# A change to a kernel

A Trainium2 kernel in raw Bass. Each change is traced through the code before it is run; then its result is given, and at the end why.

## The inputs

From the reference program:

~~~python
D_MODEL = 1024
BATCH = 1
SEQ = 256
DEPTH = 2
ROPE_THETA = 500000.0
NORM_EPS = 1e-6
LN_EPS = 1e-5
Q_BLOCK = 128
N_EVEN = (DEPTH + 1) // 2
N_ODD = DEPTH // 2
A_WIDTH = D_MODEL // 2
A_QK_DIM = 64
A_HEADS = A_WIDTH // (2 * A_QK_DIM)
A_V_DIM = 2 * A_QK_DIM
A_ROT = A_QK_DIM // 4
B_WIDTH = D_MODEL // 2
B_GROUPS = 4
B_GROUP_CH = B_WIDTH // B_GROUPS
B_CHUNK = 128
EVEN_IN = 3 * A_WIDTH + 2 * B_WIDTH
C_WIDTH = D_MODEL // 2
C_WINDOWS = (2, 4, 8, 16)
C_GROUPS = len(C_WINDOWS)
C_GROUP_CH = C_WIDTH // C_GROUPS
D_HEADS = 8
D_NOPE = 64
D_ROPE = 32
D_V = 64
D_Q_RANK = 384
D_KV_RANK = 256
D_WIDTH = D_HEADS * D_V
ODD_IN = C_WIDTH + D_Q_RANK + D_KV_RANK + D_ROPE
FFN_DENSE = 2816
N_EXPERTS = 8
TOP_K = 2
FFN_EXPERT = 3584
kernel_name = "hybrid_diffattn_sgu_pool_mla_moe"
~~~

The reference program's inputs, by name, type and shape:

~~~text
x: float32 [1, 256, 1024]
norm_mix_even: float32 [1, 1024]
w_in_even: float32 [1, 1024, 2560]
lam_q1: float32 [1, 64]
lam_k1: float32 [1, 64]
lam_q2: float32 [1, 64]
lam_k2: float32 [1, 64]
subln_g: float32 [1, 128]
sgu_ln_g: float32 [1, 512]
sgu_ln_b: float32 [1, 512]
sgu_w: float32 [1, 4, 128, 128]
sgu_b: float32 [1, 4, 128]
w_out_even: float32 [1, 1024, 1024]
norm_ffn_even: float32 [1, 1024]
ffn_wg: float32 [1, 1024, 2816]
ffn_wu: float32 [1, 1024, 2816]
ffn_wd: float32 [1, 2816, 1024]
norm_mix_odd: float32 [1, 1024]
w_in_odd: float32 [1, 1024, 1184]
pool_w: float32 [1, 4, 128, 128]
pool_scale: float32 [1, 512]
q_norm_g: float32 [1, 384]
w_uq: float32 [1, 384, 768]
kv_norm_g: float32 [1, 256]
w_ukv: float32 [1, 256, 1024]
w_out_odd: float32 [1, 1024, 1024]
norm_ffn_odd: float32 [1, 1024]
router: float32 [1, 1024, 8]
moe_wg: float32 [1, 8, 1024, 3584]
moe_wu: float32 [1, 8, 1024, 3584]
moe_wd: float32 [1, 8, 3584, 1024]
final_norm: float32 [1024]
~~~

## The kernel

This version passes the check below. Parts that the changes do not touch are left out, as marked.

~~~python
import math
from contextlib import ExitStack
import numpy as np
import concourse.bass as bass
from concourse import mybir
F32 = mybir.dt.float32
F32R = mybir.dt.float32r
I32 = mybir.dt.int32
ALU = mybir.AluOpType
ACT = mybir.ActivationFunctionType
AX = mybir.AxisListType
P = 128
D = 1024
S = 256
T = S // P
# ... lines 16 to 25 left out
NE, FE = 8, 3584
FB = FE // 512
SLOTS = P
EXTRA = 2 * S // (SLOTS + 1)
ITEMS = NE + EXTRA
# ... lines 31 to 70 left out
def trunk(nc, A, consts_d, bands_d, out):
    units, groups = [], {}
    def add(name, src, shape, quantum):
# ... lines 74 to 76 left out
    def add_out(name, w):
        rows = w[512 * (name == "oe"):512 * (name == "oe") + 512, :].rearrange("(c p) n -> p c n", p=P)
# ... lines 79 to 90 left out
    def add_down(f):
        w = widths[f]
        rows = A["ffn_wd"][0][512 * f:512 * f + w, :].rearrange("(c p) n -> p c n", p=P)
# ... lines 94 to 116 left out
    Q1 = units[-1].first + units[-1].quanta
    quanta = [(u, k) for u, unit in enumerate(units) for k in range(unit.quanta)]
    RING1, RING2, NQ = 4, 7, 4
    ORDER = []
    for f in range(FB):
        ORDER += [("gate", f), ("up", f)]
        if f:
            ORDER.append(("down", f - 1))
# ... lines 125 to 132 stand in the diff
    for name, k in (("mix_even", 4), ("sgu_w", 1), ("qk_a", 8), ("mixed", 2), ("p0_a", 1), ("ob", 2),
                    ("p1_a", 2), ("oa", 2), ("ffn", 4), ("rrow", 1), ("mix_odd", 4), ("cq", 2), ("ckv", 1), ("qk_d", 8),
                    ("pooled", 4), ("p0_d", 2), ("poolout", 4), ("p1_d", 4), ("od", 2), ("router", 4), ("prefix", 1)):
        fills[name] = n
# ... lines 137 to 147 left out
    with ExitStack() as ctx:
        def sbuf(name, shape, dt=F32, on=ctx):
            return on.enter_context(nc.sbuf_tensor(name, [P] + list(shape), dt))
        def sem(name):
            return ctx.enter_context(nc.semaphore(name))
# ... lines 153 to 159 left out
        gate_of = sbuf("gate_of", [T, ITEMS])
        active = ctx.enter_context(nc.sbuf_tensor("active", [1, ITEMS + 1], I32))
        expert = ctx.enter_context(nc.sbuf_tensor("expert", [1, ITEMS], I32))
        xn = sbuf("xn", [T, D])
# ... lines 164 to 167 left out
        tokens = sbuf("tokens", [T, D])
        xg_rows = sbuf("xg_rows", [D])
        y_hi = sbuf("y_hi", [D], F32R)
        gain = sbuf("gain", [D])
        gcol = sbuf("gcol", [40])
        rw = sbuf("rw", [KC, NE])
# ... lines 174 to 180 stand in the diff
        kT = sbuf("kT", [MAPS, S], on=even)
        e = sbuf("e", [MAPS, S], on=even)
        eT = sbuf("eT", [T, MAPS, P], on=even)
# ... lines 184 to 220 left out
        gate = sbuf("gate", [T, NE], on=route)
        gtmp = sbuf("gtmp", [T, NE], on=route)
        place = sbuf("place", [T, NE], on=route)
        over = sbuf("over", [4, NE], on=route)
        wts = sbuf("wts", [T, 4], on=route)
        rows = sbuf("rows", [T, ITEMS], on=route)
        valid = sbuf("valid", [T, ITEMS], on=route)
# ... lines 228 to 230 left out
        hT_hi = sbuf("hT_hi", [2, 4, P], F32R)
        hT_lo = sbuf("hT_lo", [2, 4, P], F32R)
        y_lo = sbuf("y_lo", [D], F32R)
        pick = sbuf("pick", [T, SLOTS])
        pickT = sbuf("pickT", [S], F32R)
# ... lines 236 to 241 stand in the diff
        pooledT = qf[:, :, :, :].rearrange("p t m d -> p (t m d)")[:, 0:4 * S].rearrange("p (g s) -> p g s", g=4)
        qf_junk = qf[:, :, :, :].rearrange("p t m d -> p t (m d)")
        ps = ctx.enter_context(nc.psum_tensor("ps", [P, 8, 512], F32))
        flat = ps[:, :, :].rearrange("p b n -> p (b n)")
        xs = nc.dram_tensor("xs", (ITEMS + 1, P, D), F32, kind="Internal").ap()
        def st(name, k=0, n=None):
            at, w = dict(SSQ=(0, 8), MS=(8, 8), ROOT=(16, 8), NEGMAX=(24, 8), ESUM=(32, 8), MAX=(40, 8), EINV=(48, 8),
                         SUM=(56, 2), NEGMU=(58, 2), VSQ=(60, 2), LDOT=(62, 2), LEXP=(64, 2), NLAM=(66, 1), TMP=(67, 1),
                         JUNK=(68, 1), MARK=(69, 1), LEFT=(70, 1), NEGMAX1=(72, 8), ESUM1=(80, 8),
                         EINV1=(88, 8), RSTD=(96, 2), LNBIAS=(98, 2), RSTDQK=(100, 4),
                         SUBC=(104, 1), TABLE=(105, 1))[name]
            return stats[:, at + k:at + k + (w if n is None else n)]
# ... lines 254 to 256 left out
        ident = con("ident")
        def slot(s):
            return ring_a[:, s] if s < RING1 else ring_b[:, s - RING1]
        ident_in, const_in, x_in, lead_gain_in, grow_in, gain_in, even_in, bands_in, odd_in, rw_in = map(sem, (
            "ident_in", "const_in", "x_in", "lead_gain_in", "grow_in", "gain_in", "even_in", "bands_in", "odd_in", "rw_in"))
        loaded = [sem(f"loaded{s}") for s in range(RING2)]
        first_in = [sem(f"first_in{k}") for k in range(units[0].quanta - 1)]
        hi_done, lo_done, q_used = sem("hi_done"), sem("lo_done"), sem("q_used")
        t_ready = [sem("t_ready0"), sem("t_ready1")]
        t_free = [sem("t_free0"), sem("t_free1")]
        t_head, evacuated, kv_first = map(sem, ("t_head", "evacuated", "kv_first"))
        lead_gain_turned, lead_gain_done, gains_turned, gains_done = map(sem, (
            "lead_gain_turned", "lead_gain_done", "gains_turned", "gains_done"))
        ssq_done, ms_done, root_done, rstd_done = map(sem, ("ssq_done", "ms_done", "root_done", "rstd_done"))
        dve_chain = sem("dve_chain")
        lam_dot, lam_exp, roped = sem("lam_dot"), sem("lam_exp"), sem("roped")
        mu_done, vsq_done, ln_ready, ln_step, ln_applied = map(sem, (
            "mu_done", "vsq_done", "ln_ready", "ln_step", "ln_applied"))
        sgu_masked, ob_done, oa_done, od_done = map(sem, ("sgu_masked", "ob_done", "oa_done", "od_done"))
        scored, sc_read, negmax, exped, combined, o_ready = map(sem, (
            "scored", "sc_read", "negmax", "exped", "combined", "o_ready"))
        diag_done, row_done, fgate = sem("diag_done"), sem("row_done"), sem("fgate")
        fsilu, fmul, f_head, f_done, down_added = map(sem, ("fsilu", "fmul", "f_head", "f_done", "down_added"))
        kpe_done = sem("kpe_done")
        h_done = sem("h_done")
        logits_done, top_done, top_exp, sel_done, routed = map(sem, (
            "logits_done", "top_done", "top_exp", "sel_done", "routed"))
        rwg_done = sem("rwg_done")
# ... lines 285 to 296 stand in the diff
        def emptied(k):
            return t_free[k % 2], k // 2 + 1
        def fbank(k):
# ... lines 300 to 302 left out
        def _(sp):
            sp.dma_start(table[:, 0:P], consts_d[:, 0:P]).then_inc(ident_in, 16)
            for t in range(T):
                sp.dma_start(h[:, t, :], A["x"][0].rearrange("(t p) d -> p t d", p=P)[:, t]).then_inc(x_in, 16)
# ... lines 307 to 312 left out
            sp.dma_start(table[:, P:CONSTS], consts_d[:, P:CONSTS]).then_inc(const_in, 16)
            for u, unit in enumerate(units):
                if u == 0:
                    continue
                if u >= RING1:
                    before = units[u - RING1]
                    sp.wait_ge(lo_done, before.first + before.quanta)
                sp.dma_start(slot(u % RING1)[:, 0:unit.size].rearrange("p (c n) -> p c n", c=unit.shape[0]),
                             unit.src).then_inc(loaded[u % RING1], 16)
# ... lines 322 to 326 left out
            def load(j, i, ex, wait=True):
                kind, f = ORDER[j]
                if wait:
                    sp.wait_ge(lo_done, Q1 + QI * i + 4 * (j - RING2 + 1))
                c = 4 if kind == "down" else KC
                sp.dma_start(slot(j % RING2).rearrange("p (c n) -> p c n", c=c), source(kind, f, ex)).then_inc(
                    loaded[j % RING2], 16)
            for j in range(RING2):
                if j < RING1:
                    last = units[U1 - RING1 + j]
                    sp.wait_ge(lo_done, last.first + last.quanta)
                elif j == RING1:
                    sp.wait_ge(h_done, 4)
                load(j, 0, 0, wait=False)
            def load_tokens(n):
# ... lines 342 to 365 stand in the diff
            sp.wait_ge(stored, 16 * T)
        @block.gpsimd
        def _(pool):
# ... lines 369 to 386 left out
            for t in range(T):
                vg = proj[:, t, 2048:2560]
                pool.tensor_scalar(vg, vg, st("ROOT", t, 1), st("LNBIAS", t, 1), ALU.mult, ALU.add).then_inc(ln_step, 1)
# ... lines 390 to 392 left out
                pool.tensor_tensor(vg, vg, gain[:, 512:1024], ALU.add).then_inc(ln_applied, 1)
# ... lines 394 to 402 left out
            pool.dma_start(xs.rearrange("n p d -> p n d"), zeros[:, :].rearrange("p (u d) -> p u d", u=1).to_broadcast(
                [P, ITEMS + 1, D])).then_inc(xs_cleared, 16)
# ... lines 405 to 407 left out
            pool.wait_ge(rows_done, 1)
            for t in range(T):
                for n in range(2):
# ... lines 411 to 416 stand in the diff
            heads_made = [0]
            copy = nc.scalar.activation
            for name in GCOLS:
# ... lines 420 to 423 left out
            def hi_upto(n):
                while split[0] < min(n, Q1):
# ... lines 426 to 432 left out
                    if q >= NQ:
                        act.wait_ge(q_used, q - NQ + 1)
                    copy(w_hi[:, q % NQ, 0:w], slot(u % RING1)[:, k * w:(k + 1) * w], ACT.Copy).then_inc(hi_done, 1)
                    split[0] += 1
            def norm_sums(srcs, junk):
                for c, src in enumerate(srcs):
                    copy(junk[c], src, ACT.Square, accum_out=st("SSQ", c, 1)).then_inc(ssq_done, 1)
            def half_sums(half, tiles=range(T)):
                for t in tiles:
                    cols = slice(512 * half, 512 * half + 512)
                    copy(xn[:, t, cols], h[:, t, cols], ACT.Square,
                         accum_out=st("SSQ", 2 * half + t, 1)).then_inc(ssq_done, 1)
            def root(n, w, at=0):
                act.wait_ge(ms_done, n)
                copy(st("ROOT", at, w), st("MS", at, w), ACT.Sqrt).then_inc(root_done, 1)
# ... lines 448 to 464 left out
            def evac(k, dst, src):
                act.wait_ge(*filled(k))
                copy(dst, src, ACT.Copy).then_inc(t_free[k % 2], 1)
# ... lines 468 to 640 left out
            act.wait_ge(q_used, end("pool"))
# ... lines 642 to 649 left out
            for f in range(4):
# ... lines 651 to 654 left out
                copy(xt_hi[:, f, :], ps[:, 6 + k % 2, 0:256], ACT.Copy, scale=pool_s[:, f:f + 1]).then_inc(t_head, 1)
# ... lines 656 to 679 left out
            copy(wts[:, :, 1:2], wts[:, :, 0:1], ACT.Exp).then_inc(top_exp, 1)
            assert split[0] == Q1
            def expert_head(i, q):
                j, k = q // 4, q % 4
                if k == 0:
                    fills_before = U1 // RING1 if j % RING2 < RING1 else 0
                    act.wait_ge(loaded[j % RING2], 16 * (fills_before + UI // RING2 * i + j // RING2 + 1))
                act.wait_ge(q_used, Q1 + QI * i + q - NQ + 1)
                nc.scalar.activation(w_hi[:, (Q1 + q) % NQ, 0:1024], slot(j % RING2)[:, 1024 * k:1024 * k + 1024],
                                     ACT.Copy).then_inc(hi_done, 1)
            def gathered_heads(n):
# ... lines 691 to 746 stand in the diff
            chain = [0]
            split = [0]
            v = nc.vector
            def link(ins):
                chain[0] += 1
                ins.then_inc(dve_chain, 1)
                dve.wait_ge(dve_chain, chain[0])
            def lo_upto(n):
                while split[0] < min(n, Q1):
# ... lines 756 to 759 left out
                    v.tensor_tensor(w_lo[:, q % NQ, 0:w], slot(u % RING1)[:, k * w:(k + 1) * w],
                                    w_hi[:, q % NQ, 0:w].bitcast(F32), ALU.subtract).then_inc(lo_done, 1)
                    split[0] += 1
            ssq = [0]
            roots = [0]
            heads_seen = [0]
            def mean_eps(w, width, eps=NORM_EPS, src="SSQ"):
                v.tensor_scalar(st("MS", 0, w), st(src, 0, w), 1.0 / width, eps, ALU.mult, ALU.add).then_inc(ms_done, 1)
# ... lines 768 to 771 left out
            def rstd(halves=True):
                ssq[0] += 4 if halves else 2
                dve.wait_ge(ssq_done, ssq[0])
                if halves:
                    link(v.tensor_tensor(st("SSQ", 0, 2), st("SSQ", 0, 2), st("SSQ", 2, 2), ALU.add))
# ... lines 777 to 1084 left out
            v.tensor_tensor(rwg[:, :, :], rw[:, :, :], gcol[:, GCOLS["norm_ffn_odd"]:GCOLS["norm_ffn_odd"] + KC].rearrange(
                "p (c u) -> p c u", u=1).to_broadcast([P, KC, NE]), ALU.mult).then_inc(rwg_done, 1)
# ... lines 1087 to 1095 left out
            for half in range(2):
                cols = slice(512 * half, 512 * half + 512)
# ... lines 1098 to 1118 left out
            link(v.tensor_tensor(flat1, flat1, flat2, ALU.add))
            link(v.reduce_sum(rank[:, :, :], cmp1[:, :, :, :], AX.X))
            v.tensor_scalar(sel[:, :, :], rank[:, :, :], 2.0, None, ALU.is_lt).then_inc(sel_done, 1)
            for half in range(2):
                cols = slice(512 * half, 512 * half + 512)
# ... lines 1124 to 1131 stand in the diff
            dve.wait_ge(*filled(k))
            v.tensor_copy(over[:, 2, :], ps[:, 6 + k % 2, 16:24])
            link(v.tensor_scalar(place[:, :, :], ps[:, 6 + k % 2, 0:T * NE].rearrange("p (t n) -> p t n", t=T), 1.0, None,
                                 ALU.add))
            link(v.tensor_tensor(place[:, :, :], place[:, :, :], sel[:, :, :], ALU.mult))
            link(v.tensor_scalar(slot_of[:, :, 0:NE], place[:, :, :], -1.0, None, ALU.add))
# ... lines 1138 to 1148 left out
            def extras():
# ... lines 1150 to 1153 left out
                v.tensor_scalar(place[:, :, :], slot_of[:, :, 0:NE], -float(SLOTS), None, ALU.add)
                one = cmp2[:, 0, 0:EXTRA, :]
                nth = con("iota8")[:, 0:EXTRA].rearrange("p (x u) -> p x u", u=1).to_broadcast([P, EXTRA, NE])
                link(v.tensor_tensor(one, over[:, 1, :].rearrange("p (u b) -> p u b", u=1).to_broadcast([P, EXTRA, NE]),
                                     nth, ALU.is_equal))
                link(v.tensor_tensor(one, one, o_row.to_broadcast([P, EXTRA, NE]), ALU.mult))
# ... lines 1160 to 1167 stand in the diff
                        row = src[:, t, :].rearrange("p (u b) -> p u b", u=1).to_broadcast([P, EXTRA, NE])
                        ins = v.tensor_tensor(cmp1[:, t, 0:EXTRA, :], row, one, ALU.mult)
                    link(ins)
                    link(v.reduce_sum(dst[:, :, NE:ITEMS], cmp1[:, :, 0:EXTRA, :], AX.X))
                v.memset(st("JUNK"), 0.0).then_inc(routed, 1)
                dve.wait_ge(routed, 1)
            def token_rows():
                slots = slot_of[:, :, 0:ITEMS]
                v.tensor_scalar(valid[:, :, :], slots, 0.0, None, ALU.is_ge)
                link(v.tensor_scalar(rows[:, :, :], slots, float(SLOTS), None, ALU.is_lt))
                link(v.tensor_tensor(valid[:, :, :], valid[:, :, :], rows[:, :, :], ALU.mult))
                nth = con("iota")[:, 0:ITEMS].rearrange("p (u n) -> p u n", u=1).to_broadcast([P, T, ITEMS])
                v.scalar_tensor_tensor(out=rows[:, :, :], in0=nth, scalar=float(SLOTS), in1=slots, op0=ALU.mult, op1=ALU.add)
                used = over[:, 3, 0:EXTRA].rearrange("p (u n) -> p u n", u=1).to_broadcast([P, T, EXTRA])
                link(v.tensor_tensor(valid[:, :, NE:ITEMS], valid[:, :, NE:ITEMS], used, ALU.mult))
                link(v.scalar_tensor_tensor(out=rows[:, :, :], in0=rows[:, :, :], scalar=1.0, in1=valid[:, :, :], op0=ALU.add,
                                            op1=ALU.mult))
                for t in range(T):
                    v.reduce_sum(row_f[:, t, 0:1], rows[:, t, :], AX.X)
                    ins = v.reduce_max(row_f[:, t, 1:2], rows[:, t, :], AX.X)
# ... lines 1188 to 1193 stand in the diff
                v.tensor_tensor(w_lo[:, (Q1 + q) % NQ, 0:1024], slot(j % RING2)[:, 1024 * k:1024 * k + 1024],
                                w_hi[:, (Q1 + q) % NQ, 0:1024].bitcast(F32), ALU.subtract).then_inc(lo_done, 1)
            def choose(n):
                for t in range(T):
                    ins = v.tensor_scalar(pick[:, t, :], con("iota"), slot_of[:, t, bass.ds(n, 1)], None, ALU.is_equal)
                ins.then_inc(picked, 1)
            def gathered_rests(n):
# ... lines 1201 to 1206 stand in the diff
            gates()
# ... lines 1208 to 1270 stand in the diff
            for t in range(T):
                v.scalar_tensor_tensor(out=xn[:, t, :], in0=h[:, t, :], scalar=st("ROOT", t, 1),
                                       in1=gain[:, :], op0=ALU.mult, op1=ALU.mult).then_inc(out_ready, 1)
        @block.tensor
        def _(pe):
# ... lines 1276 to 1278 left out
            def three(out_, a_hi, a_lo, q, c0, c1, first, last):
                pe.matmul(out_, a_hi, w_hi[:, q, c0:c1], start=first, stop=False)
                pe.matmul(out_, a_hi, w_lo[:, q, c0:c1], start=False, stop=False)
                return pe.matmul(out_, a_lo, w_hi[:, q, c0:c1], start=False, stop=last)
# ... lines 1283 to 1289 left out
            def keep_pace(n, bank, w):
                for _ in range(n):
                    pe.matmul(ps[:, bank, 0:w], ident, table[:, 0:w], start=True, stop=True)
# ... lines 1293 to 1325 left out
            def mix_rows(q, c, a_hi, a_lo, banks, first):
# ... lines 1327 to 1330 left out
                ins.then_inc(q_used, 1)
# ... lines 1332 to 1483 left out
            def ffn_up(f, name):
                w, part, base = widths[f], int(name == "up"), 4 if f == 1 else 0
                unit = units[groups[name][f]]
# ... lines 1487 to 1516 left out
            def ffn_down(f):
                pe.wait_ge(f_done, f + 1)
                for n, u in enumerate(groups["down"][f:] if f == LAST else groups["down"][f:f + 1]):
                    unit = units[u]
# ... lines 1521 to 1657 left out
            for c in range(4):
                q = first("oo_mix") + c
                pe.wait_ge(lo_done, q + 1)
# ... lines 1661 to 1708 left out
            pe.matmul(o[:, NE:2 * NE], ones, sel[:, 0, :], start=False, stop=True)
            pe.matmul(o[:, 2 * NE:3 * NE], ones, sel[:, 0, :], start=True, stop=False)
            pe.matmul(o[:, 2 * NE:3 * NE], ones, sel[:, 1, :], start=False, stop=True).then_inc(t_ready[k % 2], 1)
# ... lines 1712 to 1720 stand in the diff
                        ins = pe.transpose(o, xg_rows[:, P * c:P * (c + 1)], ident)
                    else:
                        for t in range(T):
# ... lines 1724 to 1732 stand in the diff
                    pe.wait_ge(lo_done, Q1 + QI * i + q + 1)
                    for c in range(2):
                        kc = 2 * kq + c
# ... lines 1736 to 1795 stand in the diff
       "moe_wg", "moe_wu", "moe_wd", "final_norm"]
def kernel(**inputs):
    import numpy as np
# ... lines 1799 to 1809 left out
~~~

## The check

Each version is built for the chip and then run in the instruction-level simulator with its race detector on. The run must end, and the outputs must be finite and agree with the reference within bounds. A version can fail by a data race, a semaphore race, a deadlock, NaN or inf, wrong values, a read of memory that it has not written, or a refusal by the build. The simulator fills memory that was never written with NaN and refuses most reads of bytes that still belong to an earlier tile. The race detector takes semaphore waits and drains, with what follows from them, as order. Queue order serves between TensorE's matmuls and transposes, except in the row-tile case below; on another engine it does not order a compute instruction's write after an earlier compute instruction's read, whatever the distance. It also counts as data races, when nothing orders them, two engines on one PSUM bank and 32-partition quadrant, reads included; two matmuls from different row tiles of one tiling mode into one bank and quadrant; and two Pool instructions in which different Q7 cores both read or both write the same 16 partitions, the cores being counted from each operand's start partition. A wait on an engine's compute instruction covers its earlier compute instructions. Most reads of SBUF or PSUM bytes last written under another tensor's name are refused, padding included.

## Change 1, to the kernel above

~~~diff
--- before.py
+++ after.py
@@ -125,8 +125,7 @@
     ORDER.append(("down", FB - 1))
     UI = len(ORDER)
     QI = 4 * UI
-    EARLY = 4
-    AHEAD = NQ + EARLY
+    AHEAD = 2 * NQ
     assert UI % RING2 == 0 and QI % NQ == 0 and U1 % RING1 == 0
     pos_of = {o: n for n, o in enumerate(ORDER)}
     fills, n = {}, 0
@@ -174,7 +173,8 @@
         rwg = sbuf("rwg", [KC, NE])
         row_f = sbuf("row_f", [T, 2])
         row_of = ctx.enter_context(nc.sbuf_tensor("row_of", [P, T, 2], I32))
-        sbuf("pad_small", [70])
+        gate_kept = sbuf("gate_kept", [T, 2])
+        sbuf("pad_small", [66])
         even = ExitStack()
         proj = sbuf("proj", [T, 2560], on=even)
         qT = sbuf("qT", [MAPS, S], on=even)
@@ -236,6 +236,7 @@
         ring_b = sbuf("ring_b", [RING2 - RING1, 4096])
         g_act = xn[:, 0, 0:512]
         g_mul = xn[:, 0, 512:1024]
+        y_kept = xn[:, 1, :]
         e_first = xn[:, 0, :].rearrange("p (m k) -> p m k", m=MAPS)
         kf = xn[:, :, 0:768].rearrange("p t (m d) -> p t m d", m=MAPS)
         bands = eT2[:, :, :, :].rearrange("p t m q -> p (t m q)")[:, 0:4 * 384].rearrange("p (g s) -> p g s", g=4)
@@ -285,12 +286,14 @@
         xn_done = sem("xn_done")
         zeroed, xs_cleared, rows_done, xs_in, xg_loaded = map(sem, (
             "zeroed", "xs_cleared", "rows_done", "xs_in", "xg_loaded"))
+        y_out, y_stored, kept_in, kept_added = map(sem, ("y_out", "y_stored", "kept_in", "kept_added"))
         picked, gathered, pickT_ready, pickT_done, xg_head, xg_rest = map(sem, (
             "picked", "gathered", "pickT_ready", "pickT_done", "xg_head", "xg_rest"))
         silu_done, mul_done, hT_ready, hT_head, hT_rest = map(sem, (
             "silu_done", "mul_done", "hT_ready", "hT_head", "hT_rest"))
-        y_head, y_rest, scattered, added = map(sem, ("y_head", "y_rest", "scattered", "added"))
-        experts_done, out_ready, stored = sem("experts_done"), sem("out_ready"), sem("stored")
+        y_head, y_rest, scattered, added, last_added = map(sem, (
+            "y_head", "y_rest", "scattered", "added", "last_added"))
+        out_ready, stored = sem("out_ready"), sem("stored")
         block = ctx.enter_context(nc.Block())
         def filled(k):
             return t_ready[k % 2], k // 2 + 1
@@ -342,24 +345,32 @@
                 sp.wait_ge(xs_in, 16 * 2 * T)
                 sp.wait_ge(gathered, n)
                 sp.dma_start(xg_rows[:, :], xs[n]).then_inc(xg_loaded, 16)
+            def keep_rows(n):
+                sp.wait_ge(y_out, 2 * n + 3)
+                sp.dma_start(xs[n], y_kept).then_inc(y_stored, 16)
             for j in range(RING2, UI):
                 load(j, 0, 0)
                 if j == 10:
                     load_tokens(1)
-            with sp.Fori(1, NE) as i:
+            with sp.Fori(1, NE - 1) as i:
                 for j in range(UI):
                     load(j, i, i)
-                    if j == 10:
+                    if j == 8:
+                        keep_rows(i - 1)
+                    elif j == 10:
                         load_tokens(i + 1)
+            for j in range(UI):
+                load(j, NE - 1, NE - 1)
+                if j == 8:
+                    keep_rows(NE - 2)
             sp.wait_ge(routed, 1)
+            extra_count = sp.value_load(active[0:1, 0:1], min_val=0, max_val=EXTRA)
             with sp.Fori(NE, ITEMS) as i:
-                on = sp.value_load(active[0:1, bass.ds(i, 1)], min_val=0, max_val=1)
-                with sp.If(on > 0):
+                with sp.If(extra_count + NE - i > 0):
                     ex = sp.value_load(expert[0:1, bass.ds(i, 1)], min_val=0, max_val=NE - 1)
+                    load_tokens(i)
                     for j in range(UI):
                         load(j, i, ex)
-                        if j == 10:
-                            load_tokens(i + 1)
             for t in range(T):
                 sp.wait_ge(out_ready, t + 1)
                 sp.dma_start(out[0].rearrange("(t p) d -> p t d", p=P)[:, t], xn[:, t, :]).then_inc(stored, 16)
@@ -411,6 +422,15 @@
                     pool.indirect_dma_start(xs.rearrange("n p d -> (n p) d"),
                                             bass.IndirectOffsetOnAxis(row_of[:, t, n:n + 1], 0), tokens[:, t, :],
                                             None).then_inc(xs_in, 16)
+            pool.wait_ge(xs_in, 16 * 2 * T)
+            pool.wait_ge(gathered, 1)
+            pool.wait_ge(y_stored, 16 * (NE - 1) + 1)
+            for n in range(2):
+                if n:
+                    pool.wait_ge(kept_added, T)
+                for t in range(T):
+                    pool.indirect_dma_start(tokens[:, t, :], None, xs.rearrange("n p d -> (n p) d"),
+                                            bass.IndirectOffsetOnAxis(row_of[:, t, n:n + 1], 0)).then_inc(kept_in, 16)
         @block.scalar
         def _(act):
             split = [0]
@@ -691,56 +711,76 @@
                 act.wait_ge(gathered, n + 1)
                 nc.scalar.activation(xg_hi[:, :, :], ps[:, 0:2, :].rearrange("p b (c s) -> p (b c) s", s=P),
                                      ACT.Copy).then_inc(xg_head, 1)
+            def y_rows(i, half):
+                if half == 0:
+                    act.wait_ge(y_stored, 16 * i + 1)
+                    act.wait_ge(q_used, Q1 + QI * (i + 1))
+                nc.scalar.activation(y_kept[:, 512 * half:512 * half + 512], ps[:, 4 + half, :],
+                                     ACT.Copy).then_inc(y_out, 1)
+            def y_heads(i):
+                act.wait_ge(q_used, Q1 + QI * (i + 1))
+                for half in range(2):
+                    nc.scalar.activation(y_hi[:, 512 * half:512 * half + 512], ps[:, 4 + half, :],
+                                         ACT.Copy).then_inc(y_head, 1)
+            def item_heads(i, start, by_product):
+                done = [start]
+                def heads_upto(n):
+                    while done[0] < n:
+                        expert_head(i, done[0])
+                        done[0] += 1
+                def heads_ahead(unit):
+                    heads_upto(min(4 * (pos_of[unit] + 1) + NQ - 1, QI))
+                def hT_heads(f):
+                    act.wait_ge(hT_ready, FB * i + f + 1)
+                    nc.scalar.activation(hT_hi[:, f % 2], ps[:, 7, :].rearrange("p (c s) -> p c s", c=4),
+                                         ACT.Copy).then_inc(hT_head, 1)
+                for f in range(FB):
+                    if f:
+                        heads_ahead(("gate", f))
+                        hT_heads(f - 1)
+                    heads_ahead(("up", f))
+                    act.wait_ge(q_used, Q1 + QI * i + 4 * (pos_of[("up", f)] + 1))
+                    if f:
+                        act.wait_ge(mul_done, FB * i + f)
+                    nc.scalar.activation(g_act, ps[:, 2 * (f % 2), :], ACT.Silu).then_inc(silu_done, 1)
+                    if by_product and f == 3:
+                        act.wait_ge(pickT_ready, i - NE + 2)
+                        nc.scalar.activation(pickT[:, :], ps[:, 6, 0:S], ACT.Copy).then_inc(pickT_done, 1)
+                heads_ahead(("down", FB - 2))
+                hT_heads(FB - 1)
+                if not by_product:
+                    gathered_heads(i + 1)
+                heads_upto(QI)
+                if not by_product:
+                    heads_upto(QI + NQ)
+                    y_rows(i, 0)
+                    heads_upto(QI + NQ + 1)
+                    y_rows(i, 1)
+                    heads_upto(QI + AHEAD)
             for q in range(NQ - 1):
                 expert_head(0, q)
             gathered_heads(0)
+            copy(st("MARK"), ident[:, 0:1], ACT.Copy).then_inc(y_out, 1)
+            copy(st("LEFT"), ident[:, 0:1], ACT.Copy).then_inc(y_stored, 1)
             for q in range(NQ - 1, AHEAD):
                 expert_head(0, q)
+            with act.Fori(0, NE - 1) as i:
+                item_heads(i, AHEAD, False)
+            item_heads(NE - 1, AHEAD, True)
             act.wait_ge(routed, 1)
-            with act.Fori(0, ITEMS) as i:
-                on = act.value_load(active[0:1, bass.ds(i, 1)], min_val=0, max_val=1)
-                with act.If(on > 0):
-                    done = [AHEAD]
-                    def heads_upto(n):
-                        while done[0] < min(n, QI):
-                            expert_head(i, done[0])
-                            done[0] += 1
-                    def heads_ahead(unit):
-                        heads_upto(4 * (pos_of[unit] + 1) + NQ - 1)
-                    def hT_heads(f):
-                        act.wait_ge(hT_ready, FB * i + f + 1)
-                        nc.scalar.activation(hT_hi[:, f % 2], ps[:, 7, :].rearrange("p (c s) -> p c s", c=4),
-                                             ACT.Copy).then_inc(hT_head, 1)
-                    heads_upto(NQ + EARLY)
-                    act.wait_ge(q_used, Q1 + QI * i + EARLY + 1)
-                    act.wait_ge(pickT_ready, i + 1)
-                    nc.scalar.activation(pickT[:, :], ps[:, 6, 0:S], ACT.Copy).then_inc(pickT_done, 1)
-                    for f in range(FB):
-                        if f:
-                            heads_ahead(("gate", f))
-                            hT_heads(f - 1)
-                        heads_ahead(("up", f))
-                        act.wait_ge(q_used, Q1 + QI * i + 4 * (pos_of[("up", f)] + 1))
-                        if f:
-                            act.wait_ge(mul_done, FB * i + f)
-                        nc.scalar.activation(g_act, ps[:, 2 * (f % 2), :], ACT.Silu).then_inc(silu_done, 1)
-                    heads_ahead(("down", FB - 2))
-                    hT_heads(FB - 1)
-                    gathered_heads(i + 1)
-                    heads_upto(QI)
-                    following = act.value_load(active[0:1, bass.ds(i + 1, 1)], min_val=0, max_val=1)
-                    with act.If(following > 0):
-                        for q in range(NQ - 1):
-                            expert_head(i, QI + q)
-                    act.wait_ge(q_used, Q1 + QI * (i + 1))
-                    for half in range(2):
-                        nc.scalar.activation(y_hi[:, 512 * half:512 * half + 512], ps[:, 4 + half, :],
-                                             ACT.Copy).then_inc(y_head, 1)
-                    with act.If(following > 0):
-                        for q in range(NQ - 1, AHEAD):
-                            expert_head(i, QI + q)
-            act.wait_ge(experts_done, 1)
-            norm_sums([h[:, t, :] for t in range(T)], [xn[:, t, :] for t in range(T)])
+            extra_count = act.value_load(active[0:1, 0:1], min_val=0, max_val=EXTRA)
+            with act.Fori(NE, ITEMS) as i:
+                with act.If(extra_count + NE - i > 0):
+                    y_heads(i - 1)
+                    gathered_heads(i)
+                    item_heads(i, 0, True)
+            copy(st("TABLE"), ident[:, 0:1], ACT.Sqrt)
+            y_heads(extra_count + NE - 1)
+            act.wait_ge(y_stored, 16 * (NE - 1) + 1)
+            for half in range(2):
+                for t in range(T):
+                    act.wait_ge(last_added, T * half + t + 1)
+                    half_sums(half, (t,))
             root(9, 2)
         @block.vector
         def _(dve):
@@ -1124,8 +1164,6 @@
                 ins = v.scalar_tensor_tensor(out=tokens[:, 1, cols], in0=h[:, 1, cols], scalar=st("RSTD", 1, 1),
                                              in1=gain[:, cols], op0=ALU.mult, op1=ALU.mult)
             ins.then_inc(xn_done, 1)
-            v.memset(active[0:1, 0:NE], 1)
-            v.memset(active[0:1, ITEMS:ITEMS + 1], 0)
             v.memset(slot_of[:, :, ITEMS:ITEMS + 1], -1.0)
             link(v.memset(expert[0:1, 0:NE], 0))
             k = fills["prefix"]
@@ -1160,8 +1198,9 @@
                 v.reduce_sum(over[:, 3, 0:EXTRA], one, AX.X)
                 which = con("iota8").rearrange("p (u b) -> p u b", u=1).to_broadcast([P, EXTRA, NE])
                 link(v.tensor_tensor(cmp2[:, 1, 0:EXTRA, :], one, which, ALU.mult))
-                v.tensor_copy(active[0:1, NE:ITEMS], over[0:1, 3, 0:EXTRA])
+                v.reduce_sum(over[0:1, 0, 0:1], over[0:1, 3, 0:EXTRA], AX.X)
                 link(v.reduce_sum(over[:, 2, 0:EXTRA], cmp2[:, 1, 0:EXTRA, :], AX.X))
+                v.tensor_copy(active[0:1, 0:1], over[0:1, 0, 0:1])
                 v.tensor_copy(expert[0:1, NE:ITEMS], over[0:1, 2, 0:EXTRA])
                 for src, dst in ((place, slot_of), (gate, gate_of)):
                     for t in range(T):
@@ -1188,6 +1227,13 @@
                 link(ins)
                 link(v.tensor_tensor(row_f[:, :, 0:1], row_f[:, :, 0:1], row_f[:, :, 1:2], ALU.subtract))
                 v.tensor_scalar(row_of[:, :, :], row_f[:, :, :], -1.0, None, ALU.add).then_inc(rows_done, 1)
+            def kept_gates():
+                kept = NE - 1
+                for n in range(2):
+                    link(v.tensor_tensor(valid[:, :, 0:kept], rows[:, :, 0:kept], row_f[:, :, n:n + 1].to_broadcast(
+                        [P, T, kept]), ALU.is_equal))
+                    link(v.tensor_tensor(valid[:, :, 0:kept], valid[:, :, 0:kept], gate_of[:, :, 0:kept], ALU.mult))
+                    link(v.reduce_sum(gate_kept[:, :, n:n + 1], valid[:, :, 0:kept], AX.X))
             def expert_rest(i, q):
                 j, k = q // 4, q % 4
                 dve.wait_ge(hi_done, Q1 + QI * i + q + 1)
@@ -1201,6 +1247,58 @@
                 dve.wait_ge(xg_head, n + 1)
                 v.tensor_tensor(xg_lo[:, :, :], ps[:, 0:2, :].rearrange("p b (c s) -> p (b c) s", s=P),
                                 xg_hi[:, :, :].bitcast(F32), ALU.subtract).then_inc(xg_rest, 1)
+            def kept_rows(n, t):
+                dve.wait_ge(kept_in, 16 * T * (n + 1))
+                if n:
+                    dve.wait_ge(kept_added, T)
+                v.scalar_tensor_tensor(out=h[:, t, :], in0=tokens[:, t, :], scalar=gate_kept[:, t, n:n + 1], in1=h[:, t, :],
+                                       op0=ALU.mult, op1=ALU.add).then_inc(kept_added, 1)
+            def y_rests(n):
+                for half in range(2):
+                    dve.wait_ge(y_head, 2 * n + half + 1)
+                    v.tensor_tensor(y_lo[:, 512 * half:512 * half + 512], ps[:, 4 + half, :],
+                                    y_hi[:, 512 * half:512 * half + 512].bitcast(F32),
+                                    ALU.subtract).then_inc(y_rest, 1)
+            def add_rows(i, n, signal):
+                for half in range(2):
+                    cols = slice(512 * half, 512 * half + 512)
+                    dve.wait_ge(scattered, 2 * n + half + 1)
+                    for t in range(T):
+                        v.scalar_tensor_tensor(out=h[:, t, cols], in0=ps[:, 2 * (t + 1) + half, :],
+                                               scalar=gate_of[:, t, bass.ds(i, 1)], in1=h[:, t, cols],
+                                               op0=ALU.mult, op1=ALU.add).then_inc(signal, 1)
+            def item_rests(i, start, by_product, kept=False):
+                done = [start]
+                def rests_upto(n):
+                    while done[0] < n:
+                        expert_rest(i, done[0])
+                        done[0] += 1
+                def rests_ahead(unit):
+                    rests_upto(min(4 * (pos_of[unit] + 1) + NQ - 1, QI))
+                def hT_rests(f):
+                    dve.wait_ge(hT_head, FB * i + f + 1)
+                    v.tensor_tensor(hT_lo[:, f % 2], ps[:, 7, :].rearrange("p (c s) -> p c s", c=4),
+                                    hT_hi[:, f % 2].bitcast(F32), ALU.subtract).then_inc(hT_rest, 1)
+                for f in range(FB):
+                    if f:
+                        rests_ahead(("gate", f))
+                        hT_rests(f - 1)
+                    rests_ahead(("up", f))
+                    dve.wait_ge(silu_done, FB * i + f + 1)
+                    if f:
+                        dve.wait_ge(hT_ready, FB * i + f)
+                    v.tensor_tensor(g_mul, g_act, ps[:, 2 * (f % 2) + 1, :], ALU.mult).then_inc(mul_done, 1)
+                    if by_product and f == 0:
+                        choose(i)
+                    if kept and f >= 3:
+                        kept_rows((f - 3) // 2, (f - 3) % 2)
+                rests_ahead(("down", FB - 2))
+                hT_rests(FB - 1)
+                if not by_product:
+                    gathered_rests(i + 1)
+                    rests_upto(QI + AHEAD)
+                else:
+                    rests_upto(QI)
             choose(0)
             for q in range(NQ - 1):
                 expert_rest(0, q)
@@ -1208,63 +1306,25 @@
             gathered_rests(0)
             expert_rest(0, NQ - 1)
             extras()
+            token_rows()
             for q in range(NQ, AHEAD):
                 expert_rest(0, q)
-            token_rows()
-            v.memset(st("LEFT"), 0.0).then_inc(added, 1)
-            with dve.Fori(0, ITEMS) as i:
-                on = dve.value_load(active[0:1, bass.ds(i, 1)], min_val=0, max_val=1)
-                with dve.If(on > 0):
-                    done = [AHEAD]
-                    def rests_upto(n):
-                        while done[0] < min(n, QI):
-                            expert_rest(i, done[0])
-                            done[0] += 1
-                    def rests_ahead(unit):
-                        rests_upto(4 * (pos_of[unit] + 1) + NQ - 1)
-                    def hT_rests(f):
-                        dve.wait_ge(hT_head, FB * i + f + 1)
-                        v.tensor_tensor(hT_lo[:, f % 2], ps[:, 7, :].rearrange("p (c s) -> p c s", c=4),
-                                        hT_hi[:, f % 2].bitcast(F32), ALU.subtract).then_inc(hT_rest, 1)
-                    for f in range(FB):
-                        if f:
-                            rests_ahead(("gate", f))
-                            hT_rests(f - 1)
-                        rests_ahead(("up", f))
-                        dve.wait_ge(silu_done, FB * i + f + 1)
-                        if f:
-                            dve.wait_ge(hT_ready, FB * i + f)
-                        v.tensor_tensor(g_mul, g_act, ps[:, 2 * (f % 2) + 1, :], ALU.mult).then_inc(mul_done, 1)
-                        if f == 1:
-                            dve.wait_ge(pickT_ready, i + 1)
-                            choose(i + 1)
-                    rests_ahead(("down", FB - 2))
-                    hT_rests(FB - 1)
-                    gathered_rests(i + 1)
-                    rests_upto(QI)
-                    following = dve.value_load(active[0:1, bass.ds(i + 1, 1)], min_val=0, max_val=1)
-                    with dve.If(following > 0):
-                        for q in range(NQ - 1):
-                            expert_rest(i, QI + q)
-                    for half in range(2):
-                        dve.wait_ge(y_head, 2 * i + half + 1)
-                        v.tensor_tensor(y_lo[:, 512 * half:512 * half + 512], ps[:, 4 + half, :],
-                                        y_hi[:, 512 * half:512 * half + 512].bitcast(F32),
-                                        ALU.subtract).then_inc(y_rest, 1)
-                    with dve.If(following > 0):
-                        for q in range(NQ - 1, AHEAD):
-                            expert_rest(i, QI + q)
-                    dve.wait_ge(scattered, i + 1)
-                    dve.wait_ge(added, 2 * i + 1)
-                    for t in range(T):
-                        v.scalar_tensor_tensor(out=h[:, t, :], in0=flat[:, 1024 * (t + 1):1024 * (t + 2)],
-                                               scalar=gate_of[:, t, bass.ds(i, 1)], in1=h[:, t, :],
-                                               op0=ALU.mult, op1=ALU.add).then_inc(added, 1)
-                    dve.wait_ge(added, 2 * i + 3)
-                    v.memset(st("MARK"), 0.0)
-            v.memset(st("JUNK"), 0.0).then_inc(experts_done, 1)
-            ssq[0] += 2
+            kept_gates()
+            with dve.Fori(0, NE - 1) as i:
+                item_rests(i, AHEAD, False)
+            item_rests(NE - 1, AHEAD, True, kept=True)
+            extra_count = dve.value_load(active[0:1, 0:1], min_val=0, max_val=EXTRA)
+            with dve.Fori(NE, ITEMS) as i:
+                with dve.If(extra_count + NE - i > 0):
+                    y_rests(i - NE)
+                    add_rows(i - 1, i - NE, added)
+                    gathered_rests(i)
+                    item_rests(i, 0, True)
+            y_rests(extra_count)
+            add_rows(extra_count + NE - 1, extra_count, last_added)
+            ssq[0] += 4
             dve.wait_ge(ssq_done, ssq[0])
+            link(v.tensor_tensor(st("SSQ", 0, 2), st("SSQ", 0, 2), st("SSQ", 2, 2), ALU.add))
             mean_eps(2, D)
             link(inverse(2))
             dve.wait_ge(gain_in, 16 * 4)
@@ -1712,9 +1772,10 @@
             keep_pace(5, 5, 256)
             pe.wait_ge(xn_done, 2)
             def gather(n, moved):
-                pe.wait_ge(picked, n + 1)
                 if moved:
                     pe.wait_ge(xg_loaded, 16 * n)
+                else:
+                    pe.wait_ge(picked, 1)
                 for c in range(KC):
                     o = ps[:, c // 4, P * (c % 4):P * (c % 4 + 1)]
                     if moved:
@@ -1724,9 +1785,6 @@
                             ins = pe.matmul(o, tokens[:, t, P * c:P * (c + 1)], pick[:, t, :], start=(t == 0),
                                             stop=(t == T - 1))
                 ins.then_inc(gathered, 1)
-                for t in range(T):
-                    ins = pe.transpose(ps[:, 6, P * t:P * (t + 1)], pick[:, t, :], ident)
-                ins.then_inc(pickT_ready, 1)
             def gate_up(i, part, quanta_of, first, f):
                 for kq in quanta_of:
                     q = 4 * first + kq
@@ -1736,60 +1794,70 @@
                         ins = three(ps[:, 2 * (f % 2) + part, :], xg_hi[:, kc, :], xg_lo[:, kc, :], (Q1 + q) % NQ,
                                     512 * c, 512 * c + 512, kc == 0, kc == KC - 1)
                     ins.then_inc(q_used, 1)
-            gather(0, False)
-            keep_pace(4, 5, 256)
-            pe.wait_ge(xg_head, 1)
-            pe.wait_ge(xg_rest, 1)
-            gate_up(0, 0, range(EARLY), 0, 0)
-            pe.wait_ge(routed, 1)
-            with pe.Fori(0, ITEMS) as i:
-                on = pe.value_load(active[0:1, bass.ds(i, 1)], min_val=0, max_val=1)
-                with pe.If(on > 0):
-                    def hidden(f):
-                        pe.wait_ge(mul_done, FB * i + f + 1)
-                        if f:
-                            pe.wait_ge(hT_rest, FB * i + f)
-                        for c in range(4):
-                            ins = pe.transpose(ps[:, 7, P * c:P * (c + 1)], g_mul[:, P * c:P * (c + 1)], ident)
-                        ins.then_inc(hT_ready, 1)
-                    def down(f, chunks=range(4)):
-                        pe.wait_ge(hT_rest, FB * i + f + 1)
-                        for c in chunks:
-                            q = 4 * pos_of[("down", f)] + c
-                            pe.wait_ge(lo_done, Q1 + QI * i + q + 1)
-                            for half in range(2):
-                                ins = three(ps[:, 4 + half, :], hT_hi[:, f % 2, c, :], hT_lo[:, f % 2, c, :], (Q1 + q) % NQ,
-                                            512 * half, 512 * half + 512, f == 0 and c == 0, f == FB - 1 and c == 3)
-                            ins.then_inc(q_used, 1)
-                    for f in range(FB):
-                        if f == 1:
-                            pe.wait_ge(added, 2 * i + 1)
-                        if f >= 2:
-                            pe.wait_ge(mul_done, FB * i + f - 1)
-                        gate_up(i, 0, range(0 if f else EARLY, 4), pos_of[("gate", f)], f)
-                        if f:
-                            hidden(f - 1)
-                        gate_up(i, 1, range(4), pos_of[("up", f)], f)
-                        if f:
-                            down(f - 1, range(4 if f < FB - 1 else 3))
-                    hidden(FB - 1)
-                    down(FB - 2, range(3, 4))
-                    pe.wait_ge(pickT_done, i + 1)
+            def item(i, by_product):
+                def hidden(f):
+                    pe.wait_ge(mul_done, FB * i + f + 1)
+                    if f:
+                        pe.wait_ge(hT_rest, FB * i + f)
+                    for c in range(4):
+                        ins = pe.transpose(ps[:, 7, P * c:P * (c + 1)], g_mul[:, P * c:P * (c + 1)], ident)
+                    ins.then_inc(hT_ready, 1)
+                def down(f, chunks=range(4)):
+                    pe.wait_ge(hT_rest, FB * i + f + 1)
+                    for c in chunks:
+                        q = 4 * pos_of[("down", f)] + c
+                        pe.wait_ge(lo_done, Q1 + QI * i + q + 1)
+                        for half in range(2):
+                            ins = three(ps[:, 4 + half, :], hT_hi[:, f % 2, c, :], hT_lo[:, f % 2, c, :], (Q1 + q) % NQ,
+                                        512 * half, 512 * half + 512, f == 0 and c == 0, f == FB - 1 and c == 3)
+                        ins.then_inc(q_used, 1)
+                pe.wait_ge(xg_head, i + 1)
+                pe.wait_ge(xg_rest, i + 1)
+                for f in range(FB):
+                    if f >= 2:
+                        pe.wait_ge(mul_done, FB * i + f - 1)
+                    gate_up(i, 0, range(4), pos_of[("gate", f)], f)
+                    if f:
+                        hidden(f - 1)
+                    gate_up(i, 1, range(4), pos_of[("up", f)], f)
+                    if f == 1 and not by_product:
+                        pe.wait_ge(y_out, 2 * i + 1)
+                    elif f == 1:
+                        pe.wait_ge(y_out, 2 * NE - 1)
+                    if f:
+                        down(f - 1, range(4 if f < FB - 1 else 3))
+                    if f == 2 and by_product:
+                        pe.wait_ge(picked, i - NE + 3)
+                        for t in range(T):
+                            ins = pe.transpose(ps[:, 6, P * t:P * (t + 1)], pick[:, t, :], ident)
+                        ins.then_inc(pickT_ready, 1)
+                hidden(FB - 1)
+                down(FB - 2, range(3, 4))
+                if not by_product:
                     gather(i + 1, True)
-                    down(FB - 1)
-                    pe.wait_ge(xg_head, i + 2)
-                    pe.wait_ge(xg_rest, i + 2)
-                    following = pe.value_load(active[0:1, bass.ds(i + 1, 1)], min_val=0, max_val=1)
-                    with pe.If(following > 0):
-                        gate_up(i, 0, range(EARLY), UI, 0)
+                down(FB - 1)
+                if by_product:
+                    pe.wait_ge(pickT_done, i - NE + 2)
                     for half in range(2):
-                        pe.wait_ge(y_rest, 2 * i + half + 1)
+                        pe.wait_ge(y_rest, 2 * (i - NE + 1) + half + 1)
                         for t in range(T):
                             o = ps[:, 2 * (t + 1) + half, :]
                             pe.matmul(o, pickT[:, P * t:P * (t + 1)], y_hi[:, 512 * half:512 * half + 512], start=True, stop=False)
                             ins = pe.matmul(o, pickT[:, P * t:P * (t + 1)], y_lo[:, 512 * half:512 * half + 512], start=False,
                                             stop=True)
-                    ins.then_inc(scattered, 1)
+                        ins.then_inc(scattered, 1)
+            gather(0, False)
+            keep_pace(4, 5, 256)
+            with pe.Fori(0, NE - 1) as i:
+                item(i, False)
+            item(NE - 1, True)
+            pe.wait_ge(routed, 1)
+            extra_count = pe.value_load(active[0:1, 0:1], min_val=0, max_val=EXTRA)
+            with pe.Fori(NE, ITEMS) as i:
+                with pe.If(extra_count + NE - i > 0):
+                    gather(i, True)
+                    pe.wait_ge(added, 4 * (i - NE + 1))
+                    item(i, True)
 INS = ["x", "norm_mix_even", "w_in_even", "lam_q1", "lam_k1", "lam_q2", "lam_k2", "subln_g", "sgu_ln_g", "sgu_ln_b",
        "sgu_w", "sgu_b", "w_out_even", "norm_ffn_even", "ffn_wg", "ffn_wu", "ffn_wd", "norm_mix_odd", "w_in_odd",
        "pool_w", "pool_scale", "q_norm_g", "w_uq", "kv_norm_g", "w_ukv", "w_out_odd", "norm_ffn_odd", "router",
~~~

### Trace

1. Hunks in order.
- `AHEAD = 2 * NQ` is 8, as before; `EARLY` goes.
- `gate_kept` [T,2] is 16 bytes; `pad_small` drops from 70 to 66 floats.
- `y_kept = xn[:, 1, :]`. New semaphores are `y_out`, `y_stored`, `kept_in`, `kept_added`, `last_added`; `experts_done` goes.
- SP: `keep_rows(n)` stores `y_kept` to `xs[n]`; the extras loop uses `extra_count`.
- Pool: four indirect gathers from `xs` into `tokens`.
- ACT, DVE, PE: items 0..6 are "kept"; item 7 and the extras are still scattered with `pickT` ("by product").
- Router: `active[0:1, 0:1]` now holds the number of extras; `kept_gates` is added.
- Tail: half-row square sums after `last_added`.

2. Constants. FB=7, UI=21, QI=84, EXTRA=512//129=3, ITEMS=11. Space: +16 −16 bytes.

3. `y_out`. The `MARK` copy gives 1 and each `y_rows(i)` adds 2, so 2i+3 after item i. SP waits `2 * n + 3`, which is 3 for n=0 and 15 for n=6. PE waits `2 * i + 1` before the first `down`: 1 at item 0, 7 at item 3, 13 at item 6. Item 7 waits `2 * NE - 1` = 15. Banks 4 and 5 are therefore not restarted while ACT copies them.

4. `y_stored`. ACT's `LEFT` copy gives 1; seven stores (n=0..5 in the loop, 6 after it) give 113. ACT waits 16i+1 before overwriting `y_kept`: 1, 17, ..., 97. Pool and the tail wait 113. Can different increments meet one wait? The Trainium skill's DMA page asks for a dedicated semaphore at 0 at first DMA use, because DMA completions arrive as separate +1s. Here the seed is ordered before store 0 (ACT waits on 1, then raises `y_out`, then SP issues), and one store is in flight at a time, so 16i+1 means store i−1 is complete. Logically this is sound. The page's "0 at first use" is not met, and a check for that would be a refusal; no printed line shows one.

5. Can SP, ACT and PE form a cycle? In item i SP loads j=0..8, then waits for `y_rows(i-1)`. Load 8 needs `lo_done` Q1+84i+8, which DVE reaches through `rests_upto(QI + AHEAD)` of the previous trip. ACT issues `heads_upto(QI + NQ)`, whose last wait is `q_used` Q1+84(i+1), then half 0. Head QI+4 needs one quantum of item i+1; PE gets it since `gathered_heads(i + 1)` and `gathered_rests(i + 1)` come earlier. Half 1 follows. No ring slot beyond j=8 is needed, so no cycle forms.

6. `xs` in DRAM. Store 0 into `xs[0]` against the token scatter: `load_tokens(1)` earlier on SP waits `xs_in, 16 * 2 * T`. Store n against the load of `xs[n]`: `xg_loaded`, gather, `xg_head`, ACT's `y_out`, SP orders them. Pool reads after 113, when the last store has landed; SP may still read `xs` for the extras meanwhile, which is no conflict.

7. `tokens`. Pool overwrites them after `xs_in` 64 (its scatters have read) and `gathered` 1 (PE has read). Round 0 gives `kept_in` 32; DVE waits 32, both DMAs. Round 1 waits `kept_added, T`; DVE waits 64. `kept_rows` at f=3,4,5,6 makes (0,0),(0,1),(1,0),(1,1). The round-1 read of `h` after its round-0 write is covered by `kept_added, T`. DVE stalling at f=3 depends on store 6 only, which does not depend on item 7's f=3.

8. Values. `rows` is (128·item+slot+1) times valid; `row_f` holds the smaller and the larger. Equality over items 0..6 picks that gate, or 0 for item 7 and the extras. The row fetched then is a finite token row times 0. Row n·128+slot of `xs` is the expert's output for that slot. `link` covers each step, and `rows` is still intact: between `token_rows` and `kept_gates` only `w_lo` is written on DVE. Storage that shares bytes with the router stack is in left-out lines; ACT's first `hT_hi` needs `mul_done`, issued after `kept_gates`.

9. `active`. `over[0:1, 3]` is complete at the `cmp2` link issued after it, though the new reduce follows that link directly; the link waits for a later DVE instruction, so it covers `over`. The reduce into `over[0:1, 0, 0:1]` is covered by the next link before the copy to int. Its old contents: the printed multiply by `o_row` was linked. The other engines wait `routed`. `extra_count + NE - i > 0` runs i=8..7+count.

10. By-product item 7. `choose(7)` makes `picked` 2; PE waits `i - NE + 3` = 2. `pickT_ready` and `pickT_done` are 1, matching. The old DVE wait on `pickT_ready` before `choose` is gone: is `pick` free? Gather 0 precedes `gathered_rests(0)`; for item 8, `scattered` lies after the transposes in PE order. Closed.

11. Scatter banks. Half 0 writes banks 2 and 4, half 1 writes 3 and 5, each after `y_rest` for that half; ACT and DVE have finished reading that bank. DVE adds half 0 from 2 and 4 while PE writes 3 and 5. For item 8, gather uses banks 0 and 1 (last `mul_done` was waited in `hidden(6)`), and `added` 4 holds its later writes. With count 0, DVE's `y_rests(0)` after the loop feeds the same scatter. `add_rows` after `kept_rows(1, 1)` on `h`: `y_rest`, then `scattered`, covers the earlier DVE writes.

12. Removed waits. PE's early `routed` and `added` waits: gate f=0 waits `xg_head` and `xg_rest`, and banks 2 and 3 of f=1 had their previous item's f=5 multiply waited by `hidden(5)`. SP's `load_tokens(8)` waits `gathered` 8, given by gathers 0..7; PE's gather 8 waits 128, eight loads.

13. `xn` and tail. `y_kept` is first written after `q_used` Q1+84, past PE's older reads. `last_added` is raised half by half: 1,2 then 3,4, matching `T * half + t + 1`. ACT's square writes into `xn` follow PE's last `g_mul` read (`q_used`) and store 6 (113). DVE waits four more `ssq_done`, adds halves with a link, and `ms_done` still counts once. The last gate index is at most 3+7=10, inside 11.

14. No failing line emerges. The riskiest new access is Pool's gather of stored rows, closed by `pool.wait_ge(y_stored, 16 * (NE - 1) + 1)`. Remaining doubt lies in the seeded DMA semaphore and in the left-out overlap of router storage. A pass is the forecast.

Verdict before the run: it passes the check (chance of passing: 77 in 100).

### Result

The version passed the check. It also gave the right result on a Trainium2 chip.

## Why change 1 passed

A near version deadlocked:

~~~text
DeadlockException: Deadlock detected!
simulate(): machine quiescent with 35 timeline(s) still parked — deadlock:
  core 0 I-1728: parked on SemWait { wait: SyncWait { sync_type: semaphore, id: 185, ant_name: Some("pickT_ready"), wait_mode: sem_ge_imm, wait_value: Some(1), wait_reg: None }, receive_overhead_ns: 8 }
  core 0 I-3542: parked on SemWait { wait: SyncWait { sync_type: semaphore, id: 120, ant_name: Some("hi_done"), wait_mode: sem_ge_imm, wait_value: Some(739), wait_reg: None }, receive_overhead_ns: 7 }
[cut]
~~~

From that version to this one:

~~~diff
--- before.py
+++ after.py
@@ -744,5 +744,5 @@
                         act.wait_ge(mul_done, FB * i + f)
                     nc.scalar.activation(g_act, ps[:, 2 * (f % 2), :], ACT.Silu).then_inc(silu_done, 1)
-                    if by_product and f == 2:
+                    if by_product and f == 3:
                         act.wait_ge(pickT_ready, i - NE + 2)
                         nc.scalar.activation(pickT[:, :], ps[:, 6, 0:S], ACT.Copy).then_inc(pickT_done, 1)
~~~

The place most likely to break was the new by-product handshake in item 7. PE raises `pickT_ready` under `if f == 2 and by_product:`, after `down(1)`. In `ORDER`, ("up", 2) is unit 6 and ("down", 1) unit 7, so `down(1)` needs quanta 28 to 31.

At f=2, `heads_ahead(("up", f))` lets ACT issue heads up to 4·7+3 = 31, that is quanta 0 to 30. Quantum 31 is missing. The near version made ACT wait there for `pickT_ready` 1, so ACT waited for PE, PE's `down(1)` for `lo_done`, DVE for `hi_done`, and `hi_done` for ACT. The code alone gives this cycle.

The message names both ends: `pickT_ready` at 1 (I-1728, so i=7, by i−8+2) and `hi_done` at 739 (I-3542). With i=7 and q=31, DVE's wait is Q1+588+32, which is 739 if Q1 is 119; Q1 is not printed, so that pair is likely.

`if by_product and f == 3:` removes it. ACT has then passed `heads_ahead(("gate", 3))` (39 heads) and `heads_ahead(("up", 3))` (43), and its wait on `q_used` for unit 9 already lies behind PE's transposes. `picked` 2 comes from `choose(i)` at DVE's f=0.

The trace in hindsight. The forecast rested on many closed counts, but step 10 only matched the values (`pickT_ready` and `pickT_done` "are 1, matching") and did not ask how many heads ACT has issued when it waits. That look-ahead, 31 quanta at f=2 against 43 at f=3, is the real risk, and step 5's cycle check covered only the kept items. Step 4's doubt about a DMA semaphore seeded with 1 is settled for this kernel by the simulator and by the chip's right result. Step 8 left the router storage overlap open, and step 9 relied on `o_row`, whose definition is left out; the pass shows no fault from either. Step 14 put the Pool gather first, which was not where the near version failed.

To carry over. When a wait on another engine is put into a loop that also feeds that engine ahead of time, count the units already issued at that point against those the other engine needs before its signal; matching semaphore values alone does not exclude a cycle.
